# Transformer block: attention, convolution, product-key experts and a gated per-layer embedding

A Trainium2 kernel in Tile, and a series of changes to it. Each change is traced through the code, then its result is given.

The kernel carries 512 tokens, as four blocks of 128, through a normalised mix of attention and gated convolution, a product-key expert layer and a per-layer embedding. `Stream` loads weights ahead and splits those not marked `raw` into F32R high and low halves, which `mm3` multiplies in three TensorE products accumulated in PSUM. Blocks 0 and 1 fetch their expert rows with `indirect_dma_start` steps that `bg` spends as paced background work, while blocks 2 and 3 use a dense loop over 128 expert chunks. Most PSUM tiles come from `bank`, which rotates over the one-buffer tags `b0` to `b7` with a separate counter for each group of tags. Under `tc.manual_schedule()` the work is emitted as written, and Tile supplies the semaphores and hands out slots.

## The inputs

The reference program's inputs, by name, type and shape:

~~~text
x: float32 [1, 512, 2048]
p: float32 [1, 1, 512, 256]
g_mix: float32 [1, 2048]
w_in: float32 [1, 2048, 8704]
g_q: float32 [1, 128]
g_k: float32 [1, 128]
conv_w: float32 [1, 3, 1024]
w_attn_out: float32 [1, 1024, 2048]
w_conv_out: float32 [1, 1024, 2048]
w_out: float32 [1, 2048, 2048]
g_ffn: float32 [1, 2048]
w_peer_q: float32 [1, 2048, 2048]
peer_sub_keys: float32 [1, 8, 2, 128, 128]
peer_u: float32 [1, 16384, 2048]
peer_v: float32 [1, 16384, 2048]
g_ple: float32 [1, 2048]
w_ple: float32 [1, 256, 2048]
w_ple_gate: float32 [1, 2048, 2048]
~~~

## The kernel

This version passes the check below. Parts that the changes do not touch are left out, as marked.

~~~python
from contextlib import ExitStack
import numpy as np
import concourse.bass as bass
import concourse.tile as tile
from concourse import mybir
from concourse._compat import with_exitstack
F32 = mybir.dt.float32
F32R = mybir.dt.float32r
BF16 = mybir.dt.bfloat16
I32 = mybir.dt.int32
U32 = mybir.dt.uint32
AF = mybir.ActivationFunctionType
ALU = mybir.AluOpType
AX = mybir.AxisListType
P = 128
D = 2048
S = 512
NB = S // P
KC = D // P
HD = 128
NQ, NKV = 8, 2
ATTN_W = 1024
KV_W = 256
CONV_W = 1024
OFF_CH = ATTN_W + 2 * KV_W
OFF_CB = OFF_CH + CONV_W
OFF_CC = OFF_CB + CONV_W
OFF_GA = OFF_CC + CONV_W
OFF_GC = OFF_GA + D
W_IN = OFF_GC + D
PH = 8
TOPK = 16
PLE = 256
EPS = 1e-6
GRID_W = 64
NE = 16384
KKY = 2
WSG = 1
BGQ = 2.2
WSR = 8
BGA = 1.0
BGE = 0
LA = 48
BGV = 1.5
WSP = 8
WS0 = 4
BGF = 1.6
EV0 = 2
BG0 = 0.85
BGU = 1.5
BG1 = 2.2
BG2 = 5.0
BGD = 0.93
STEP = 2.45
VB = 7
WSH = 8
LAGC = 8
AHEAD = 3
NACT = 4
NROWS = 4
@with_exitstack
def block_kernel(ctx: ExitStack, tc: tile.TileContext, a, out):
    nc = tc.nc
    ctx.enter_context(tc.manual_schedule())
    def pool(name, bufs=1, **kw):
        return tc.tile_pool(name=name, bufs=bufs, **kw)
    cp = ctx.enter_context(pool("const"))
    wp = ctx.enter_context(pool("wts", side="right"))
    dp = ctx.enter_context(pool("dram", space=bass.MemoryType.DRAM))
    pp = ctx.enter_context(pool("psum", space=bass.MemoryType.PSUM))
    LOW, HIGH = ("b0", "b1", "b2", "b3"), ("b4", "b5", "b6", "b7")
    highs = ExitStack()
    high = [highs.enter_context(pool("psum_high", space=bass.MemoryType.PSUM))]
    every = [LOW + HIGH]
    banks_used = {}
    def bank(name, group=None):
        group = group or every[0]
        i = banks_used[group] = banks_used.get(group, -1) + 1
        tag = group[i % len(group)]
        return (pp if tag in LOW else high[0]).tile([P, 512], F32, name=name, tag=tag, bufs=1)
    class Stream:
        def __init__(self):
            self.items, self.loaded, self.parts, self.halves = [], 0, [], []
            self.used, self.share, self.turn = 0, 0, 0
        def add(self, w, k0, kn, n0, nn, raw=False, tile_of=None):
            self.items.append((w, k0, kn, n0, nn, raw, tile_of))
        def load(self, n=4):
            while self.loaded < len(self.items):
                w, k0, kn, n0, nn, raw, tile_of = self.items[self.loaded]
                if self.loaded >= self.used + getattr(tile_of, "depth", n):
                    break
                t = tile_of() if tile_of else wp.tile([P, kn * nn], F32, name="wraw", tag="wraw", bufs=4)
                src = w(k0, kn, n0, nn)
                if len(src.shape) == 4:
                    nc.sync.dma_start(t.rearrange("p (g k n) -> p g k n", g=src.shape[1], n=nn), src)
                else:
                    nc.sync.dma_start(t.rearrange("p (k n) -> p k n", k=kn), src)
                t = t.rearrange("p (k n) -> p k n", k=kn)
                kp = kn if raw else 512 // nn
                first = len(self.parts)
                for k in range(0, kn, kp):
                    self.parts.append((t[:, k:k + kp, :], raw))
                self.halves.append((first, kp, kn))
                self.loaded += 1
        def split(self, upto):
            for i in range(getattr(self, "done", 0), min(upto + 1, len(self.parts))):
                t, raw = self.parts[i]
                if not raw:
                    sh = [P, t.shape[1], t.shape[2]]
                    h = wp.tile(sh, F32R, name="wh", tag="wh", bufs=4)
                    l = wp.tile(sh, F32R, name="wl", tag="wl", bufs=4)
                    nc.scalar.activation(h, t, AF.Copy)
                    self.turn = self.turn % 8 + self.share
                    (nc.gpsimd if self.turn >= 8 else nc.vector).tensor_sub(l, t, h.bitcast(F32))
                    self.parts[i] = ((h, l), raw)
                self.done = i + 1
        def next(self):
            self.load()
            first, kp, kn = self.halves[self.used]
            self.used += 1
            self.load()
            stream = self
            class Piece:
                def __getitem__(self, j):
                    i = first + j // kp
                    stream.split(i + AHEAD)
                    t, raw = stream.parts[i]
                    if raw:
                        return t[:, j % kp, :]
                    return t[0][:, j % kp, :], t[1][:, j % kp, :]
            return Piece()
    class Ring:
        depth = 4 + 2 * NROWS - 1
        def __init__(self):
            self.i = 0
        def __call__(self):
            i = self.i % (4 + 2 * NROWS)
            self.i += 1
            if i < 4:
                return wp.tile([P, 1024], F32, name="wraw", tag="wraw", bufs=4)
# ... lines 141 to 143 left out
    def laid(name, kn0, nn0, off=0):
        w = a[name]
        def piece(k0, kn, n0, nn):
            j, n = k0 // kn0, kn // kn0
            assert nn == nn0 and (n0 - off) % nn == 0 and n * kn0 == kn and j * kn0 == k0
# ... lines 149 to 160 left out
    w_pg, w_pl = laid("w_ple_gate", 2, 512), laid("w_ple", 2, 512)
    def cols_f(w, kt, n0, raw=False, tile_of=None):
        for k0 in range(0, kt, 4):
            ws.add(w, k0, 4, n0, 256, raw, tile_of)
    def cols_t(w, kt, n0):
        for k0 in range(0, kt, 2):
            ws.add(w, k0, 2, n0, 512)
    for first in (True, False):
# ... lines 169 to 182 left out
        for h in range(PH):
            cols_f(w_pq, KC, 256 * h, first)
    def mm3(ps, ah, al, bh, bl, first, last):
        nc.tensor.matmul(ps, ah, bh, start=first, stop=False)
        nc.tensor.matmul(ps, ah, bl, start=False, stop=False)
        nc.tensor.matmul(ps, al, bh, start=False, stop=last)
    ident = cp.tile([P, P], F32, name="ident")
    nc.gpsimd.memset(ident, 0.0)
    nc.gpsimd.affine_select(out=ident, in_=ident, compare_op=ALU.not_equal, fill=1.0, base=0,
                            pattern=[[-1, P]], channel_multiplier=1)
    def bcast(src, n):
        return bass.AP(tensor=src.tensor, offset=src.offset, ap=[[0, P], [1, n]])
    def rstd_of(ss, n, scale, dst, tmp_pool, nm):
        v = tmp_pool.tile([P, n], F32, name=nm + "v", tag="nt_v")
        r = tmp_pool.tile([P, n], F32, name=nm + "r", tag="nt_r")
        q = tmp_pool.tile([P, n], F32, name=nm + "q", tag="nt_q")
        nc.vector.tensor_scalar(v, ss, scale, EPS, op0=ALU.mult, op1=ALU.add)
        nc.scalar.activation(r, v, AF.Sqrt)
        nc.vector.reciprocal(r, r)
        nc.vector.tensor_mul(q, r, r)
        nc.vector.tensor_mul(q, q, v)
        nc.vector.tensor_scalar(q, q, -0.5, 1.5, op0=ALU.mult, op1=ALU.add)
        nc.vector.tensor_mul(dst, r, q)
    sm = ctx.enter_context(pool("small"))
    def transposed(src, hT, lT, b, nm):
        get = src if callable(src) else lambda q4: src[:, q4 * 512:(q4 + 1) * 512]
        ahead = [get(0), get(1)]
        late = []
        for q4 in range(4):
            s_ = ahead.pop(0)
            ps = bank(nm, LOW + HIGH[:2])
            for j in range(4):
                nc.tensor.transpose(ps[:, j * P:(j + 1) * P], s_[:, j * P:(j + 1) * P], ident)
            if q4 + 2 < 4:
                ahead.append(get(q4 + 2))
            pv = ps.rearrange("p (j t) -> p j t", t=P)
            hs = hT[:, q4 * 4:q4 * 4 + 4, b * P:(b + 1) * P]
            nc.scalar.activation(hs, pv, AF.Copy)
            late.append((lT[:, q4 * 4:q4 * 4 + 4, b * P:(b + 1) * P], pv, hs))
            if q4:
                l, p0_, h0_ = late.pop(0)
                nc.vector.tensor_sub(l, p0_, h0_.bitcast(F32))
        l, p0_, h0_ = late.pop(0)
        nc.vector.tensor_sub(l, p0_, h0_.bitcast(F32))
    def turner(srcs, gain, tile_of, group=None, keep=None):
        scaled = {}
        def scale(q4):
            if q4 < 4:
                cs_ = slice(q4 * 512, (q4 + 1) * 512)
                for i, (x, r, dst, b) in enumerate(srcs):
                    t = scaled[q4, i] = tile_of()
                    nc.vector.scalar_tensor_tensor(t, x[:, cs_], r, gain[:, cs_], op0=ALU.mult, op1=ALU.mult)
                    if keep is not None and i == 0:
                        nc.scalar.activation(keep[:, cs_], t, AF.Copy)
        def turn(q4):
            if q4 < 4:
                pss = []
                for i in range(len(srcs)):
                    t = scaled.pop((q4, i))
                    ps = bank("tq", group)
                    for j in range(4):
                        nc.tensor.transpose(ps[:, j * P:(j + 1) * P], t[:, j * P:(j + 1) * P], ident)
                    pss.append(ps)
                scale(q4 + 2)
                for (x, r, dst, b), ps in zip(srcs, pss):
                    pv = ps.rearrange("p (j t) -> p j t", t=P)
                    d = [y[:, q4 * 4:q4 * 4 + 4, b * P:(b + 1) * P] for y in dst]
                    nc.scalar.activation(d[0], pv, AF.Copy)
                    if len(d) > 1:
                        nc.vector.tensor_sub(d[1], pv, d[0].bitcast(F32))
        scale(0)
        scale(1)
        turn(0)
        return turn
    xv = a["x"][0].rearrange("(b p) d -> b p d", p=P)
    TB = 2 * P
    TR = S - P
    u_t, v_t = a["peer_u"][0], a["peer_v"][0]
    gd = dp.tile([16, P, P, 16], F32, name="gd")
    gad = dp.tile([LA - LAGC, P, TB], F32, name="gad")
    x1d = dp.tile([2, P, D], F32, name="x1d")
    x2d = dp.tile([P, D], F32, name="x2d")
    idxA, gateA, dots, rsA, gp, x2A = {}, {}, {}, {}, [], {}
    def block_tiles(p_, b):
        idxA[b] = p_.tile([P, P], I32, name=f"idx{b}")
        gateA[b] = p_.tile([P, P], F32, name=f"gateA{b}")
        dots[b] = p_.tile([P, P], F32, name=f"dots{b}")
    def rows(nm="rows"):
        return rp.tile([P, D], F32, name=nm, tag="rows", bufs=NROWS)
    tbufs = [4]
    def tmp(shape, dt=F32, nm="t1"):
        return lt.tile([P] + shape, dt, name=nm, tag="t1", bufs=tbufs[0])
    def tA_pair():
        return [lta.tile([P, KC, P], F32R, name="tA" + s, tag="tA" + s) for s in "HL"]
    ssq = sm.tile([P, 4, 4], F32, name="ssq3")
    def square(x, acc):
        junk = sm.tile([P, 512], BF16, name="junk")
        nc.scalar.activation(junk, x, AF.Square, accum_out=acc)
    class Bg:
        def __init__(self):
            self.gens, self.ahead, self.out, self.credit = [], [], 0, 0.0
        def add(self, g):
            self.gens.append(g)
        def fill(self):
            while self.gens:
                s = getattr(self, "held", None) or next(self.gens[0], None)
                self.held = None
                if s is None:
                    self.gens.pop(0)
                elif self.out + s[0] > NROWS:
                    self.held = s
# ... lines 294 to 298 left out
        def settle(self):
            while self.ahead:
                self.step(False)
        def step(self, fill=True):
            if fill:
                self.fill()
# ... lines 305 to 310 left out
            return True
        def __call__(self, us):
            self.credit = min(self.credit + us, 30.0)
            while self.credit > 0 and self.step():
                pass
        def drain(self):
            while self.step():
                pass
    bg = Bg()
    def gather(dst, src, ix):
        nc.gpsimd.indirect_dma_start(out=dst, out_offset=None, in_=src,
                                     in_offset=bass.IndirectOffsetOnAxis(ap=ix, axis=0))
# ... lines 323 to 325 left out
            def issue_h2():
                g.extend([rows("gffn1"), rows("x1")])
                nc.gpsimd.dma_start(g[0], bcast(a["g_ffn"], D))
                nc.gpsimd.dma_start(g[1], x1d[1])
# ... lines 330 to 337 left out
            def issue(k=k, t=t):
                t.append(rows())
                gather(t[0], u_t, idxA[b][:, k:k + 1])
            def consume(k=k, t=t):
                nc.vector.scalar_tensor_tensor(t[0], t[0], 1.0, gp[0], op0=ALU.mult, op1=ALU.mult,
                                               accum_out=dots[b][:, k:k + 1])
            yield 1, STEP, issue, consume
    def v_steps(b):
        def start():
            nc.scalar.activation(dots[b], dots[b], AF.Gelu)
            nc.vector.tensor_mul(dots[b], dots[b], gateA[b])
        for k in range(P):
            t = []
            def issue(k=k, t=t):
                t.append(rows())
                gather(t[0], v_t, idxA[b][:, k:k + 1])
# ... lines 354 to 362 left out
        def issue_x():
            x.append(rows("x2"))
            nc.gpsimd.dma_start(x[0], x1d[b])
# ... lines 366 to 375 left out
    def w_out(srcs, xts, us):
        nb = len(xts)
        ssn = sm.tile([P, nb, 4], F32, name="ssn", tag="ssn")
# ... lines 379 to 393 left out
        ssr = sm.tile([P, nb], F32, name="ssr", tag="ssr")
        rs1 = sm.tile([P, nb], F32, name="rs1", tag="rs1")
# ... lines 396 to 398 left out
    def load_gffn(t):
        nc.sync.dma_start(t, bcast(a["g_ffn"], D))
        return t
    io16 = cp.tile([P, TOPK], BF16, name="io16")
    nc.gpsimd.iota(io16, pattern=[[1, TOPK]], base=0, channel_multiplier=0,
                   allow_small_or_imprecise_dtypes=True)
    io128 = cp.tile([P, P], F32, name="io128")
    nc.gpsimd.iota(io128, pattern=[[1, P]], base=0, channel_multiplier=0,
                   allow_small_or_imprecise_dtypes=True)
    def load_keys(kt):
        nc.sync.dma_start(kt, a["peer_keys_cols"])
        return kt.rearrange("p (q t) -> p q t", t=P)
# ... lines 411 to 421 left out
    class Sel:
        def __init__(self, nb):
            self.nb = nb
            self.tv = lt.tile([P, nb, PH, TOPK], F32, name="tv", tag=f"tv{nb}")
            self.ij = [lt.tile([P, nb, P], F32, name=f"ij{s}", tag=f"ij{s}{nb}") for s in range(2)]
            self.gate = lt.tile([P, nb, P], F32, name="gate", tag=f"gate{nb}")
        def head(self, h, hp):
            nb, tv = self.nb, self.tv
            def t_(shape, dt, n, bufs=1):
                return lt.tile([P, nb] + shape, dt, name=n, tag=n, bufs=bufs)
            sv = t_([2, TOPK], F32, "sv")
            si = t_([2, TOPK], U32, "si")
            z = t_([2, P], F32, "z")
            rows_ = [[(hp[:, b, s, :], z[:, b, s, :], sv[:, b, s, :], si[:, b, s, :]) for b in range(nb)]
                     for s in range(2)]
            for r in (rows_ if nb > 1 else [rows_[0] + rows_[1]]):
                top16(r)
                yield
            sif = t_([2, TOPK], BF16, "sif")
            cand = t_([100], F32, "cand")
            z2 = lt.tile([P, nb, 100], F32, name="z2", tag="z")
            tp = t_([3, TOPK], U32, "tp")
            for lo, hi, a0, a1, w in ((0, 48, 0, 3, 16), (48, 100, 3, 16, 4)):
                sh = [P, nb, a1 - a0, w]
                nc.vector.tensor_tensor(cand[:, :, lo:hi].rearrange("p n (a b) -> p n a b", b=w),
                                        sv[:, :, 0, a0:a1, None].to_broadcast(sh),
                                        sv[:, :, 1, None, 0:w].to_broadcast(sh), op=ALU.add)
            nc.vector.tensor_copy(sif, si)
            top16([(cand[:, b], z2[:, b], tv[:, b, h, :], tp[:, b, 0, :]) for b in range(nb)])
            yield
            nc.vector.tensor_single_scalar(tp[:, :, 1], tp[:, :, 0], 4, op=ALU.logical_shift_right)
            nc.vector.tensor_single_scalar(tp[:, :, 2], tp[:, :, 0], 2, op=ALU.logical_shift_right)
            pf = t_([3, TOPK], F32, "pf")
            nc.vector.tensor_copy(pf, tp)
            ab = t_([2, TOPK], BF16, "ab")
            nc.vector.scalar_tensor_tensor(ab[:, :, 0], pf[:, :, 2], -9.0, pf[:, :, 1], op0=ALU.add, op1=ALU.max)
            nc.vector.tensor_scalar(pf[:, :, 1], ab[:, :, 0], 12.0, 36.0, op0=ALU.mult, op1=ALU.min)
            nc.vector.scalar_tensor_tensor(pf[:, :, 2], ab[:, :, 0], 4.0, pf[:, :, 1], op0=ALU.mult, op1=ALU.add)
            nc.vector.tensor_sub(ab[:, :, 1], pf[:, :, 0], pf[:, :, 2])
            eqs = [t_([TOPK, TOPK], BF16, "eq", 2) for _ in range(2)]
            sh = [P, nb, TOPK, TOPK]
            wide = [ab[:, :, s, :, None].to_broadcast(sh) for s in range(2)]
            if nb > 1:
                for s, eq in enumerate(eqs):
                    nc.scalar.activation(eq, wide[s], AF.Copy)
                yield
                wide = eqs
            for s, eq in enumerate(eqs):
                nc.vector.tensor_tensor(eq, wide[s], io16[:, None, None, :].to_broadcast(sh), op=ALU.is_equal)
                nc.vector.tensor_tensor(eq, eq, sif[:, :, s, None, :].to_broadcast(sh), op=ALU.mult)
                nc.vector.reduce_sum(self.ij[s][:, :, h * TOPK:(h + 1) * TOPK], eq, axis=AX.X)
                if s == 0:
                    yield
        def finish(self):
            nb = self.nb
            tvv = self.tv.rearrange("p b h k -> p (b h) k")
            gv = self.gate.rearrange("p b (h k) -> p (b h) k", k=TOPK)
            nc.vector.tensor_tensor(gv, tvv, tvv[:, :, 0:1].to_broadcast([P, nb * PH, TOPK]), op=ALU.subtract)
            gf = self.gate.rearrange("p b n -> p (b n)")
            nc.scalar.activation(gf, gf, AF.Exp)
            gs = lt.tile([P, nb * PH], F32, name="gs", tag="gs")
            nc.vector.reduce_sum(gs, gv, axis=AX.X)
            nc.vector.reciprocal(gs, gs)
            nc.vector.tensor_mul(gv, gv, gs[:, :, None].to_broadcast([P, nb * PH, TOPK]))
    HB, hpB = 10, {}
    def scores(h, psA, psB, sel, blk):
        qA = tmp([256], nm="qa")
        nc.scalar.activation(qA, psA[:, :256], AF.Copy)
        hp = lt.tile([P, 1, 2, P], F32, name="hp", tag="hp", bufs=2)
        if psB:
            qB = lt.tile([P, 2, TB], F32, name="qb", tag="h2B", bufs=HB)
            hpB[h] = lt.tile([P, 2, 2, P], F32, name="hpB", tag="h2B", bufs=HB)
            for s in range(2):
                nc.scalar.activation(qB[:, s, :], psB[s][:, :TB], AF.Copy)
        yield
        pt = bank("qt", ("b3",))
        for s in range(2):
            nc.tensor.transpose(pt[:, s * P:(s + 1) * P], qA[:, s * P:(s + 1) * P], ident)
        qt = tmp([256], nm="qt")
        nc.scalar.activation(qt, pt[:, :256], AF.Copy)
        if psB:
            pk = bank("ks", ("b3",))
            for b in range(2):
                for s in range(2):
                    i = b * 2 + s
                    nc.tensor.matmul(pk[:, i * P:(i + 1) * P], qB[:, s, b * P:(b + 1) * P], keysT[:, 2 * h + s, :],
                                     start=True, stop=True)
            nc.scalar.activation(hpB[h].rearrange("p b s n -> p (b s n)"), pk, AF.Copy)
        yield
        pk = bank("ks", ("b3",))
        for s in range(2):
            nc.tensor.matmul(pk[:, s * P:(s + 1) * P], qt[:, s * P:(s + 1) * P], keysT[:, 2 * h + s, :],
                             start=True, stop=True)
        nc.scalar.activation(hp[:, 0].rearrange("p s n -> p (s n)"), pk[:, :256], AF.Copy)
        yield
        yield from sel.head(h, hp)
        hs = slice(h * TOPK, (h + 1) * TOPK)
        i, j = (x[:, 0, hs] for x in sel.ij)
        nc.vector.scalar_tensor_tensor(i, i, 128.0, j, op0=ALU.mult, op1=ALU.add)
        nc.vector.tensor_copy(idxA[blk][:, hs], i)
        bg.add(u_steps(blk, h))
    def peer_q(tA, tB, sel, blk, us, before=None):
        run = []
        def advance():
            for g in list(run):
                if next(g, 0) == 0:
                    run.remove(g)
        for h in range(PH):
            psA = bank("qA", ("b0",) if tB else ("b0", "b1"))
            psB = [bank("qB", (t,)) for t in ("b1", "b2")] if tB else None
            for k4 in range(4):
                if h == 0 and before:
                    before(k4)
                w = ws.next()
                for j in range(4):
                    k = k4 * 4 + j
                    f, e = k == 0, k == KC - 1
                    if len(tA) == 1:
                        nc.tensor.matmul(psA[:, :256], tA[0][:, k, :], w[j], start=f, stop=e)
                    else:
                        mm3(psA[:, :256], tA[0][:, k, :], tA[1][:, k, :], *w[j], f, e)
                    if tB:
                        for s in range(2):
                            ns = slice(s * P, (s + 1) * P)
                            mm3(psB[s][:, :TB], w[j][0][:, ns], w[j][1][:, ns], tB[0][:, k, :], tB[1][:, k, :], f, e)
                advance()
                bg(us)
            run.append(scores(h, psA, psB, sel, blk))
            advance()
        def rest():
            while run:
                advance()
                yield 3.0
        return rest()
    def finish_A(b, sel):
        sel.finish()
        nc.vector.tensor_copy(gateA[b], sel.gate[:, 0, :])
        bg.add(v_steps(b))
# ... lines 560 to 564 left out
    hR = [actp.tile([P, KC, TR], F32R, name="hR" + s) for s in "HL"]
# ... lines 566 to 569 left out
    HW_ = P + 2
    x1_0 = fp.tile([P, D], F32, name="x1_0")
    h0 = [fp.tile([P, KC, P], F32R, name="h0" + s) for s in "HL"]
    conv0 = [fp.tile([P, 8, P], F32R, name="conv0" + s) for s in "HL"]
    attn0 = [fp.tile([P, 8, P], F32R, name="attn0" + s) for s in "HL"]
    kT = ap_.tile([P, NKV, S], F32, name="kT")
    vsb = ap_.tile([P, NB, KV_W], F32, name="vsb")
    cosT = ap_.tile([P, NB, HD], F32, name="cosT")
    sinT = ap_.tile([P, NB, HD], F32, name="sinT")
    gqk = ap_.tile([P, 2, HD], F32, name="gqk")
    cwT = ap_.tile([P, 24], F32, name="cwT")
    halo = ap_.tile([P, 8], F32, name="halo")
    def h_of(b):
        return (h0, 0) if b == 0 else (hR, (b - 1) * P)
    def tokens_by_512(blocks, us=0, also=None, group=None):
        pss = [bank("qkv", group) for _ in blocks]
        for kt in range(8):
            w = ws.next()
            for j in range(2):
                k = kt * 2 + j
                for ps, b in zip(pss, blocks):
                    (xh, xl), t0 = h_of(b)
                    mm3(ps, xh[:, k, t0:t0 + P], xl[:, k, t0:t0 + P], w[j][0], w[j][1], k == 0, k == KC - 1)
            if also:
                also()
            bg(us)
        return pss
    with pool("p0", side="right") as p0:
        gmix = p0.tile([P, D], F32, name="gmix")
        xs = [x1_0] + [rows("x0") for _ in range(NB - 1)]
        for b in range(NB):
            if b:
                nc.sync.dma_start(xs[b], xv[b])
            else:
# ... lines 604 to 606 left out
                warm = sm.tile([P, 1], F32, name="warm", tag="rs0", bufs=4)
# ... lines 608 to 617 left out
        crow = p0.tile([24, P], F32, name="crow")
        nc.sync.dma_start(crow, a["conv_w"][0].rearrange("k (c p) -> (k c) p", p=P))
        def rms_x(b):
            sq = p0.tile([P, D], BF16, name="sq0")
            ss = sm.tile([P, 2], F32, name="ss0", bufs=2)
            rs = sm.tile([P, 1], F32, name="rs0", bufs=4)
            n = 2 if b == 0 else 1
            for x in range(n):
                cs_ = slice(x * (D // n), (x + 1) * (D // n))
                nc.scalar.activation(sq[:, cs_], xs[b][:, cs_], AF.Square, accum_out=ss[:, x:x + 1])
            if n == 2:
                nc.vector.tensor_add(ss[:, :1], ss[:, :1], ss[:, 1:])
            rstd_of(ss[:, :1], 1, 1.0 / D, rs, sm, "n0")
            return rs
        def scale_x(b, rs, eng):
            hb = rows("hb") if b == 0 else xs[b]
            if b == 0:
                for q in range(4):
                    cs_ = slice(q * 512, (q + 1) * 512)
                    eng.scalar_tensor_tensor(hb[:, cs_], xs[b][:, cs_], rs, gmix[:, cs_], op0=ALU.mult, op1=ALU.mult)
            elif eng is nc.gpsimd:
                eng.tensor_scalar_mul(hb, xs[b], rs)
                eng.tensor_mul(hb, hb, gmix)
            else:
                eng.scalar_tensor_tensor(hb, xs[b], rs, gmix, op0=ALU.mult, op1=ALU.mult)
            return hb
        def turn_x(b, hb):
            (hH, hL), t0 = h_of(b)
            transposed(hb, hH, hL, t0 // P, "tp0")
# ... lines 647 to 649 left out
        r2 = rms_x(2)
        hb2 = scale_x(2, r2, nc.gpsimd)
        turn_x(1, hb1)
        ws.split(2)
        hb3 = scale_x(3, rms_x(3), nc.gpsimd)
        qps = tokens_by_512([0], group=HIGH[2:])
        turn_x(2, hb2)
        qps += tokens_by_512([0], group=HIGH[2:])
        turn_x(3, hb3)
        ps = bank("cw", LOW)
        nc.tensor.transpose(ps[:, :24], crow, ident[:24, :24])
        nc.vector.tensor_copy(cwT, ps[:, :24])
    h0fs = ExitStack()
    h0f = h0fs.enter_context(pool("h0f", side="right")).tile([P, KC, HW_], F32, name="h0f")
    for c in range(0, KC, 4):
        cs_ = slice(c, c + 4)
        nc.gpsimd.tensor_add(h0f[:, cs_, :P], h0[0][:, cs_, :].bitcast(F32), h0[1][:, cs_, :].bitcast(F32))
    nc.gpsimd.tensor_add(h0f[:, :, P:], hR[0][:, :, :HW_ - P].bitcast(F32), hR[1][:, :, :HW_ - P].bitcast(F32))
    def norm_rope(qp, x, nb, nh, b0, gi):
        n = nb * nh
        ss = sm.tile([P, n], F32, name="ssq", tag="ssq")
        rs = sm.tile([P, n], F32, name="rsq", tag="rsq")
        xf = x.rearrange("p b h d -> p (b h d)")
        x3 = x.rearrange("p b h d -> p (b h) d")
        r = qp.tile([P, nb, nh, HD], F32, name="rot", tag="t1")
# ... lines 675 to 691 left out
        yield
    def turned(parts, dst):
        ps = bank("qkt", att_banks[0])
        n = len(parts)
# ... lines 696 to 700 left out
    def att_steps(qT, nq):
        with pool("soft", side="right") as sp:
            PT, prev, avq = {}, [], []
            def finish(h, b, pr):
                ps = bank("ptt", att_banks[0])
                for j in range(4):
                    nc.tensor.transpose(ps[:, j * P:(j + 1) * P], pr[:, j * P:(j + 1) * P], ident)
                if b == 0:
                    PT[h] = sp.tile([P, 4, nq * P], F32, name="PT", bufs=2)
                nc.scalar.activation(PT[h][:, :, b * P:(b + 1) * P],
                                     ps.rearrange("p (j t) -> p j t", t=P), AF.Copy)
                if b == nq - 1:
                    avq.append(h)
# ... lines 714 to 720 left out
            for h in range(NQ):
                for b in range(nq):
# ... lines 723 to 726 left out
                    mx = sm.tile([P, 1], F32, name="mx", bufs=2)
                    sum_ = sm.tile([P, 1], F32, name="sum", bufs=2)
                    pr = sp.tile([P, S], F32, name="pr", bufs=3)
# ... lines 730 to 742 left out
            yield
    def conv_bank(tiles, x, nt, nm, us):
        ps = bank(nm, conv_banks[0])[:, :nt]
        for k0 in (0, 8):
# ... lines 747 to 756 left out
    def conv_steps(x, nt, out_, us):
        no = out_[0].shape[2]
        with pool("cv") as cv:
            for c in range(8):
                got = []
                yield from conv_bank(got, x, nt, "ch", us)
                u = cv.tile([P, nt], F32, name="chs", bufs=2)
# ... lines 764 to 766 left out
                o = cv.tile([P, no], F32, name="cvo", bufs=2)
# ... lines 768 to 781 left out
                nc.vector.tensor_sub(out_[1][:, c, :], o, out_[0][:, c, :].bitcast(F32))
    def side_by_side(main, other, every, us):
        live = True
        for i, _ in enumerate(main):
# ... lines 786 to 790 left out
    def att0():
        with pool("qk0", side="right") as qp:
            qk = qp.tile([P, 1, NQ, HD], F32, name="qk")
            kk = qp.tile([P, NB, NKV, HD], F32, name="kk")
# ... lines 795 to 812 left out
    qT0 = fp.tile([P, NQ, P], F32, name="qT0")
# ... lines 814 to 816 left out
    h0fs.close()
    def attn_parts(qT, dst):
        for c in range(0, NQ, 2):
            nc.scalar.activation(dst[0][:, c:c + 2, :], qT[:, c:c + 2, :], AF.Copy)
            nc.vector.tensor_sub(dst[1][:, c:c + 2, :], qT[:, c:c + 2, :], dst[0][:, c:c + 2, :].bitcast(F32))
# ... lines 822 to 864 left out
    gp.append(gps.enter_context(pool("psum_rows", space=bass.MemoryType.PSUM)).tile([P, D], F32, name="gp"))
    tA = [lt.tile([P, KC, P], F32, name="tA", tag="tAH")]
    turn = turner([(x1_0, rs[:, 0:1], tA, 0)], gffn, lambda: lt.tile([P, 512], F32, name="h2T", bufs=3),
# ... lines 868 to 882 left out
    convR = [mp.tile([P, 8, TR], F32R, name="convR" + s) for s in "HL"]
    qts = ExitStack()
    qT = qts.enter_context(pool("qT", side="right")).tile([P, NQ, TR], F32, name="qT")
    def att_rest():
        with pool("qk", side="right") as qp:
            qk = qp.tile([P, NB - 1, NQ, HD], F32, name="qk")
# ... lines 889 to 906 left out
    attnR = [mb.tile([P, NQ, TR], F32R, name="attnR" + s) for s in "HL"]
# ... lines 908 to 912 left out
    mrg = mrs.enter_context(pool("mrg", side="right")).tile([P, KC, TR], F32, name="mrg")
    with pool("mix2") as m2:
        for p_ in range(8):
            sg = {}
            for nm, xh, xl, kt in (("ga", hH, hL, KC), ("gc", hH, hL, KC), ("ya", attnH, attnL, 8),
# ... lines 918 to 928 left out
                for n in range(2):
# ... lines 930 to 933 left out
                    elif nm == "gc":
                        sg["gc", n] = m2.tile([P, TR], F32, name="sgc", bufs=2)
# ... lines 936 to 946 left out
    accB = [ac.tile([P, D], F32, name=f"accB{b}") for b in range(2)]
    block_tiles(ac, 1)
    ring = ac.tile([P, 9, TB], F32, name="ring")
    mns = ExitStack()
    mn = mns.enter_context(pool("main"))
    picks = mn.tile([P, 4, TB], F32, name="picks")
    pickT = [picks[:, i, :] for i in range(4)]
    def tB_pair():
        return [mn.tile([P, KC, TB], F32R, name="tB" + s, tag="tB" + s) for s in "HL"]
    lts = ExitStack()
    lta = lts.enter_context(pool("tA"))
    x1_1 = lta.tile([P, D], F32, name="x1_1")
    mA, mB = tA_pair(), tB_pair()
    for c in range(0, KC, 2):
        for dst, t0 in ((mA, 0), (mB, P)):
# ... lines 962 to 964 left out
            nc.vector.tensor_sub(dst[1][:, c:c + 2, :], t, h.bitcast(F32))
    mrs.close()
    tbufs[0] = 3
    lt = lts.enter_context(pool("late", side="right"))
    nc.sync.dma_start(x1_1, xv[1])
    for b in range(2):
        nc.sync.dma_start(accB[b], xv[2 + b])
    gffn = load_gffn(ring[:, :8, :].rearrange("p c t -> p (c t)"))
    keysT = load_keys(lt.tile([P, D], F32, name="keysT", tag="k8"))
    rs = w_out([(mA[0], mA[1], 0), (mB[0], mB[1], 0), (mB[0], mB[1], P)], [x1_1] + accB, BG1)
    nc.sync.dma_start(x1d[1], x1_1)
    tA, tB = tA_pair(), tB_pair()
    rsA[1] = rs[:, 0:1]
    turn = turner([(accB[0], rs[:, 1:2], tB, 0), (accB[1], rs[:, 2:3], tB, 1), (x1_1, rs[:, 0:1], tA, 0)], gffn,
                  lambda: lt.tile([P, 512], F32, name="h2B", tag="h2B", bufs=HB))
    for q in range(1, 4):
        turn(q)
    sel, selB = Sel(1), Sel(2)
    ws.share = WSH
    sel_rest = peer_q(tA, tB, sel, 1, BG2)
    dns = ExitStack()
    def prepare():
        nonlocal dn
        yield from sel_rest
        finish_A(1, sel)
        yield 1.5
        for h in range(PH):
            for _ in selB.head(h, hpB[h]):
                yield 2.5
        selB.finish()
        yield 3.0
        for b in range(2):
            ps = bank("pkt", ("b2",))
            for i, t in enumerate((selB.ij[0], selB.ij[1], selB.gate)):
                nc.tensor.transpose(ps[:, i * P:(i + 1) * P], t[:, b, :], ident)
            for i in range(3):
                nc.scalar.activation(pickT[i][:, b * P:(b + 1) * P], ps[:, i * P:(i + 1) * P], AF.Copy)
        nc.scalar.mul(pickT[3], pickT[0], -1.0)
        lts.close()
        dn = dns.enter_context(pool("dense"))
        yield 1.0
        def one_hots(t0):
            oj = dn.tile([P, 4, P], F32, name="oj", tag="vraw", bufs=4)
            oi = dn.tile([P, 4, P], F32, name="oi", tag="vh" if t0 % 8 else "vl", bufs=VB)
            for i in range(NACT):
                nc.scalar.activation(oi[:, i, :], io128, AF.Abs, bias=pickT[3][:, t0 + i:t0 + i + 1])
            for i in range(NACT):
                nc.scalar.activation(oi[:, i, :], oi[:, i, :], AF.Relu, bias=pickT[2][:, t0 + i:t0 + i + 1],
                                     scale=-4.0)
            nc.vector.tensor_tensor(oj, pickT[1][:, t0:t0 + 4, None].to_broadcast([P, 4, P]),
                                    io128[:, None, :].to_broadcast([P, 4, P]), op=ALU.is_equal)
            for i in range(NACT, 4):
                t = slice(t0 + i, t0 + i + 1)
                nc.vector.tensor_scalar(
                    oi[:, i, :], io128, pickT[0][:, t], pickT[2][:, t], op0=ALU.is_equal, op1=ALU.mult)
            return oj, oi
        nxt = [one_hots(4 * i) for i in range(3)]
        for tg in range(16):
            st = dn.tile([P, P, 16], F32, name="Gst", tag="G", bufs=2)
            for q in range(4):
                t0 = tg * 16 + q * 4
                oj, oi = nxt.pop(0)
                if t0 + 12 < TB:
                    nxt.append(one_hots(t0 + 12))
                ps = bank("Gp", ("b2", "b3"))
                for i in range(4):
                    nc.tensor.matmul(ps[:, i * P:(i + 1) * P], oj[:, i, :], oi[:, i, :], start=True, stop=True)
                nc.scalar.activation(st[:, :, q * 4:q * 4 + 4].rearrange("p i t -> p t i"),
                                     ps.rearrange("p (t i) -> p t i", t=4), AF.Copy)
                yield 0.8
            nc.scalar.dma_start(gd[tg], st)
    dn = None
    NCH = NE // P
    LAG = LAGC
    uq, ga, hidp, gt = {}, {}, {}, {}
    uraw, vraw, vspl = {}, {}, {}
    def load_u(c):
        for s in range(2):
            t = wp.tile([P, D // 2], F32, name="uraw", tag="wraw", bufs=4)
            nc.sync.dma_start(t, a["peer_u_cols"][c, :, s * 1024:(s + 1) * 1024])
            uraw[c, s] = t.rearrange("p (k e) -> p k e", e=P)
    def load_v(p_, q):
        t = dn.tile([P, 2, 512], F32, name="vraw", tag="vraw", bufs=4)
        nc.sync.dma_start(t, a["peer_v_tiles"][p_, q].rearrange("p (c d) -> p c d", c=2))
        vraw[p_, q] = t
    def split_v(p_, q, parts):
        t = vraw[p_, q]
        for i in parts:
            h = dn.tile([P, 512], F32R, name="vh", tag="vh", bufs=VB)
            l = dn.tile([P, 512], F32R, name="vl", tag="vl", bufs=VB)
# ... lines 1055 to 1057 left out
    def load_G(g8):
        t = dn.tile([P, 16, 8, 16], F32, name="G", tag="G", bufs=2)
# ... lines 1060 to 1062 left out
    def split_u(c, q):
        t = uraw[c, q // 2][:, q % 2 * 4:q % 2 * 4 + 4, :]
        h = wp.tile([P, 4, P], F32R, name="uh", tag="wh", bufs=4)
        l = wp.tile([P, 4, P], F32R, name="ul", tag="wl", bufs=4)
# ... lines 1067 to 1074 left out
    def hid_of(c):
        i = c % 2
        if i == 0:
            hidp[c // 2] = [dn.tile([P, 2, TB], F32R, name="hid" + s, tag="hid" + s, bufs=4) for s in "HL"]
# ... lines 1079 to 1089 left out
    def load_ga(c):
        nc.sync.dma_start(picks[:, c % 4, :], gad[c])
# ... lines 1092 to 1106 left out
    def add_up():
        while sums:
            square(*sums.pop(0))
        while full:
            q, tb, v, last = full.pop()
            o = accB[tb][:, q * 512:(q + 1) * 512]
            nc.vector.tensor_add(o, v, o)
            if last:
                sums.append((o, ssq[:, tb, q:q + 1]))
# ... lines 1116 to 1130 left out
    SP = LA - LAG
# ... lines 1132 to 1150 left out
    for c in range(NCH + LAG):
# ... lines 1152 to 1181 left out
        for q in range(4):
# ... lines 1183 to 1186 left out
            if c < LA:
                dve += BGD
                while dve > 0:
                    dve -= next(prep, 100.0)
            if q % 2 == 1 and c >= LA:
                v_step(2 * (c - LAG) + q // 2)
            bg((BG0 if c < LA - 5 else BG0 / 3) if c < LA else BGU if c < NCH else BGV / 2)
        if c < NCH:
            t = ring[:, c % 9, :]
# ... lines 1196 to 1199 left out
                ga[c] = t
    add_up()
    add_up()
    bg.drain()
    x2A[0] = rows("x2")
    nc.sync.dma_start(x2A[0], x2d)
    dns.close()
    mns.close()
    gps.close()
    high[0] = ctx.enter_context(pool("psum_last", space=bass.MemoryType.PSUM))
    ws = Stream()
    for n in range(4):
        cols_t(w_pg, KC, n * 512)
        cols_t(w_pl, 2, n * 512)
    ov = out[0].rearrange("(b p) d -> b p d", p=P)
    ws.share = WSP
    lp = ctx.enter_context(pool("ple"))
    x2 = [x2A[0], x2A[1]] + accB
    ws.load()
    pT = [lp.tile([P, 2, S], F32R, name=nm) for nm in ("pTH", "pTL")]
    praw = lp.tile([P, 2, S], F32, name="praw")
    nc.sync.dma_start(praw, a["p_cols"].rearrange("p (j t) -> p j t", t=S))
    nc.scalar.activation(pT[0], praw, AF.Copy)
    nc.gpsimd.tensor_sub(pT[1], praw, pT[0].bitcast(F32))
    def embed(blocks, ws, kn, ssq):
        nb = len(blocks)
        zH, zL = (lp.tile([P, KC, S], F32R, name=nm, tag=nm) for nm in ("zH", "zL"))
        ss = sm.tile([P, nb], F32, name="ss3", tag="ss3")
        rs = sm.tile([P, nb], F32, name="rs3", tag="rs3")
        nc.vector.reduce_sum(ss, ssq, axis=AX.X)
        rstd_of(ss, nb, 1.0 / D, rs, sm, "n3")
        turn = turner([(x2[b], rs[:, i:i + 1], (zH, zL), i) for i, b in enumerate(blocks)], gple,
                      lambda: lp.tile([P, 512], F32, name="h3", bufs=9), HIGH)
        for n in range(4):
            ns = slice(n * 512, (n + 1) * 512)
            gts = [bank("gt", LOW) for _ in blocks]
            for k0 in range(0, KC, kn):
                if n == 0 and k0 % 4 == 0:
                    turn(k0 // 4 + 1)
                w = ws.next()
                for j in range(kn):
                    k = k0 + j
                    for i in range(nb):
                        bs = slice(i * P, (i + 1) * P)
                        mm3(gts[i], zH[:, k, bs], zL[:, k, bs], *w[j], k == 0, k == KC - 1)
            pw = [bank("pw", HIGH) for _ in blocks]
            w = ws.next()
            for j in range(2):
                for i, b in enumerate(blocks):
                    bs = slice(b * P, (b + 1) * P)
                    mm3(pw[i], pT[0][:, j, bs], pT[1][:, j, bs], w[j][0], w[j][1], j == 0, j == 1)
            for i, b in enumerate(blocks):
                sg = lp.tile([P, 512], F32, name="sg3", bufs=3)
                nc.scalar.activation(sg, gts[i], AF.Sigmoid)
                nc.vector.tensor_mul(sg, pw[i], sg)
                nc.vector.tensor_add(x2[b][:, ns], x2[b][:, ns], sg)
                nc.sync.dma_start(ov[b][:, ns], x2[b][:, ns])
    embed([2, 3, 0, 1], ws, 2, ssq)
_INS = ["x", "p", "g_mix", "w_in", "g_q", "g_k", "conv_w", "w_attn_out", "w_conv_out", "w_out",
        "g_ffn", "w_peer_q", "peer_sub_keys", "peer_u", "peer_v", "g_ple", "w_ple", "w_ple_gate"]
_FLAT = {"g_mix", "g_q", "g_k", "g_ffn", "g_ple"}
_PIECES = {"w_attn_out": (4, 256), "w_conv_out": (4, 256), "w_out": (2, 512), "w_peer_q": (4, 256),
# ... lines 1262 to 1271 left out
def columns_first(u):
    u = np.asarray(u).reshape(NE // P, P, KC, P)
    return np.ascontiguousarray(u.transpose(0, 3, 2, 1)).reshape(NE // P, P, D)
def pieces(w, kn, nn):
    w = np.asarray(w)
    k, n = w.shape
    w = w.reshape(k // (kn * P), kn, P, n // nn, nn)
    return np.ascontiguousarray(w.transpose(3, 0, 2, 1, 4)).reshape(n // nn, k // (kn * P), P, kn * nn)
def kernel(**inputs):
# ... lines 1281 to 1284 left out
    def give(name, v):
        v = np.ascontiguousarray(v)
        arrays[f"in_{name}_dram"] = v
        aps[name] = nc.dram_tensor(f"in_{name}_dram", v.shape, mybir.dt.from_np(v.dtype),
# ... lines 1289 to 1310 left out
    out = nc.dram_tensor("out_dram", (1, S, D), F32, kind="ExternalOutput").ap()
# ... lines 1312 to 1316 left out
~~~

## The check

Each version is built for the chip and then run in the instruction-level simulator with its race detector on. The run must end, and the outputs must be finite and agree with the reference within bounds. A version can fail by a data race (a PSUM bank conflict among them), a semaphore race, a deadlock, NaN or inf, wrong values, a read of memory that it has not written, or a refusal by the build. The simulator fills memory that was never written with NaN and refuses most reads of bytes that still belong to an earlier tile. Tile gives a tile its slot at its first write; tiles of one tag take their slots in the order in which the code first writes them, while other ready work may be reordered; a deadlock over slots is found when the kernel is built.

## Change 1, to the kernel above

~~~diff
--- before.py
+++ after.py
@@ -40,23 +40,23 @@
 WSR = 8
 BGA = 1.0
 BGE = 0
-LA = 48
+LA = 24
 BGV = 1.5
 WSP = 8
 WS0 = 4
 BGF = 1.6
 EV0 = 2
-BG0 = 0.85
+BG0 = 1.2
 BGU = 1.5
 BG1 = 2.2
-BG2 = 5.0
-BGD = 0.93
+BG2 = 1.5
+BGD = 1.7
 STEP = 2.45
 VB = 7
 WSH = 8
 LAGC = 8
 AHEAD = 3
-NACT = 4
+NACT = 1
 NROWS = 4
 @with_exitstack
 def block_kernel(ctx: ExitStack, tc: tile.TileContext, a, out):
@@ -210,7 +210,7 @@
         late = []
         for q4 in range(4):
             s_ = ahead.pop(0)
-            ps = bank(nm, LOW + HIGH[:2])
+            ps = bank(nm)
             for j in range(4):
                 nc.tensor.transpose(ps[:, j * P:(j + 1) * P], s_[:, j * P:(j + 1) * P], ident)
             if q4 + 2 < 4:
@@ -276,7 +276,7 @@
         return [lta.tile([P, KC, P], F32R, name="tA" + s, tag="tA" + s) for s in "HL"]
     ssq = sm.tile([P, 4, 4], F32, name="ssq3")
     def square(x, acc):
-        junk = sm.tile([P, 512], BF16, name="junk")
+        junk = wp.tile([P, 512], F32, name="junk", tag="wl", bufs=4)
         nc.scalar.activation(junk, x, AF.Square, accum_out=acc)
     class Bg:
         def __init__(self):
@@ -422,9 +422,9 @@
     class Sel:
         def __init__(self, nb):
             self.nb = nb
-            self.tv = lt.tile([P, nb, PH, TOPK], F32, name="tv", tag=f"tv{nb}")
-            self.ij = [lt.tile([P, nb, P], F32, name=f"ij{s}", tag=f"ij{s}{nb}") for s in range(2)]
-            self.gate = lt.tile([P, nb, P], F32, name="gate", tag=f"gate{nb}")
+            self.tv = lt.tile([P, nb, PH, TOPK], F32, name="tv", tag="tv")
+            self.ij = [lt.tile([P, nb, P], F32, name=f"ij{s}", tag=f"ij{s}") for s in range(2)]
+            self.gate = lt.tile([P, nb, P], F32, name="gate", tag="gate")
         def head(self, h, hp):
             nb, tv = self.nb, self.tv
             def t_(shape, dt, n, bufs=1):
@@ -483,14 +483,12 @@
             nc.vector.reduce_sum(gs, gv, axis=AX.X)
             nc.vector.reciprocal(gs, gs)
             nc.vector.tensor_mul(gv, gv, gs[:, :, None].to_broadcast([P, nb * PH, TOPK]))
-    HB, hpB = 10, {}
     def scores(h, psA, psB, sel, blk):
         qA = tmp([256], nm="qa")
         nc.scalar.activation(qA, psA[:, :256], AF.Copy)
-        hp = lt.tile([P, 1, 2, P], F32, name="hp", tag="hp", bufs=2)
+        hp = lt.tile([P, sel.nb, 2, P], F32, name="hp", tag="hp", bufs=2)
         if psB:
-            qB = lt.tile([P, 2, TB], F32, name="qb", tag="h2B", bufs=HB)
-            hpB[h] = lt.tile([P, 2, 2, P], F32, name="hpB", tag="h2B", bufs=HB)
+            qB = lt.tile([P, 2, TB], F32, name="qb", tag="h2B", bufs=6)
             for s in range(2):
                 nc.scalar.activation(qB[:, s, :], psB[s][:, :TB], AF.Copy)
         yield
@@ -506,7 +504,7 @@
                     i = b * 2 + s
                     nc.tensor.matmul(pk[:, i * P:(i + 1) * P], qB[:, s, b * P:(b + 1) * P], keysT[:, 2 * h + s, :],
                                      start=True, stop=True)
-            nc.scalar.activation(hpB[h].rearrange("p b s n -> p (b s n)"), pk, AF.Copy)
+            nc.scalar.activation(hp[:, 1:].rearrange("p b s n -> p (b s n)"), pk, AF.Copy)
         yield
         pk = bank("ks", ("b3",))
         for s in range(2):
@@ -652,11 +650,11 @@
         turn_x(1, hb1)
         ws.split(2)
         hb3 = scale_x(3, rms_x(3), nc.gpsimd)
-        qps = tokens_by_512([0], group=HIGH[2:])
+        qps = tokens_by_512([0])
         turn_x(2, hb2)
-        qps += tokens_by_512([0], group=HIGH[2:])
+        qps += tokens_by_512([0])
         turn_x(3, hb3)
-        ps = bank("cw", LOW)
+        ps = bank("cw")
         nc.tensor.transpose(ps[:, :24], crow, ident[:24, :24])
         nc.vector.tensor_copy(cwT, ps[:, :24])
     h0fs = ExitStack()
@@ -976,10 +974,10 @@
     tA, tB = tA_pair(), tB_pair()
     rsA[1] = rs[:, 0:1]
     turn = turner([(accB[0], rs[:, 1:2], tB, 0), (accB[1], rs[:, 2:3], tB, 1), (x1_1, rs[:, 0:1], tA, 0)], gffn,
-                  lambda: lt.tile([P, 512], F32, name="h2B", tag="h2B", bufs=HB))
+                  lambda: lt.tile([P, 512], F32, name="h2B", tag="h2B", bufs=6))
     for q in range(1, 4):
         turn(q)
-    sel, selB = Sel(1), Sel(2)
+    sel = Sel(3)
     ws.share = WSH
     sel_rest = peer_q(tA, tB, sel, 1, BG2)
     dns = ExitStack()
@@ -987,16 +985,11 @@
         nonlocal dn
         yield from sel_rest
         finish_A(1, sel)
-        yield 1.5
-        for h in range(PH):
-            for _ in selB.head(h, hpB[h]):
-                yield 2.5
-        selB.finish()
         yield 3.0
         for b in range(2):
             ps = bank("pkt", ("b2",))
-            for i, t in enumerate((selB.ij[0], selB.ij[1], selB.gate)):
-                nc.tensor.transpose(ps[:, i * P:(i + 1) * P], t[:, b, :], ident)
+            for i, t in enumerate((sel.ij[0], sel.ij[1], sel.gate)):
+                nc.tensor.transpose(ps[:, i * P:(i + 1) * P], t[:, 1 + b, :], ident)
             for i in range(3):
                 nc.scalar.activation(pickT[i][:, b * P:(b + 1) * P], ps[:, i * P:(i + 1) * P], AF.Copy)
         nc.scalar.mul(pickT[3], pickT[0], -1.0)
@@ -1015,7 +1008,7 @@
                                     io128[:, None, :].to_broadcast([P, 4, P]), op=ALU.is_equal)
             for i in range(NACT, 4):
                 t = slice(t0 + i, t0 + i + 1)
-                nc.vector.tensor_scalar(
+                (nc.gpsimd if i == NACT else nc.vector).tensor_scalar(
                     oi[:, i, :], io128, pickT[0][:, t], pickT[2][:, t], op0=ALU.is_equal, op1=ALU.mult)
             return oj, oi
         nxt = [one_hots(4 * i) for i in range(3)]
@@ -1031,7 +1024,7 @@
                     nc.tensor.matmul(ps[:, i * P:(i + 1) * P], oj[:, i, :], oi[:, i, :], start=True, stop=True)
                 nc.scalar.activation(st[:, :, q * 4:q * 4 + 4].rearrange("p i t -> p t i"),
                                      ps.rearrange("p (t i) -> p t i", t=4), AF.Copy)
-                yield 0.8
+                yield 1.3
             nc.scalar.dma_start(gd[tg], st)
     dn = None
     NCH = NE // P
~~~

The change retunes the constants, replaces `Sel(1)` and `Sel(2)` with `Sel(3)`, gives one one-hot column to GpSimd, lets `transposed`, `qps` and `cw` share one rotation of eight PSUM banks, and moves `junk` to `wl`. Two things are to be checked: whether no bank holding `qps` is needed again before its readers can run, and whether each `junk` obtains a `wl` slot without a circular wait.

`bank` keeps one counter per group, and every bank tag has `bufs=1`. With no group named, `transposed`, both `tokens_by_512([0])` calls and `cw` share the key `LOW + HIGH`. After the first `qps` tile come four requests from `turn_x(2, hb2)`, one from the second `qps`, then those of `turn_x(3, hb3)`. Its third, at `q4 == 2`, is the eighth, so it returns to the first `qps` bank. Counting four tiles each for blocks 0 and 1 before it, that bank is `b0`.

No line up to there reads `qps`. Only ScalarE and VectorE can read PSUM, and the Trainium skill's "PSUM — Partial Sum Buffer" calls their queues strict FIFO. A ScalarE reader stands behind that quarter's `nc.scalar.activation(hs, pv, AF.Copy)`, a VectorE reader behind its `tensor_sub`. Both need the transposes, the transposes need `b0`, and `b0` needs the reader.

`junk` must now share `wl`, which one chunk's four `ul` tiles can fill. Its printed caller, `add_up`, serves the later main loop, so the bank is met first.

Verdict: it deadlocks.

Result: the version deadlocked.

~~~text
DeadlockException: Deadlock detected!
Tile tp0_586 (needed by I-587, InstMatmult from kernel.py::215) is waiting for a slot of tag 'b0' of pool 'psum' (bufs=1); all of that tag's slots are held by qkv_287.
Tile wraw_677 (needed by I-678, InstDMACopy from kernel.py::97) is waiting for a slot of tag 'wraw' (without tag= or offset=, a tile's tag is its name) of pool 'wts' (bufs=4); all of that tag's slots are held by wraw_525, wraw_541, wraw_557, wraw_643.
If the tiles on a line above must be live at the same time, raise bufs= for their tag or give some of them another tag.
  line 1305, in kernel: with tile.TileContext(nc) as tc:
~~~

## Change 2, to the kernel above

~~~diff
--- before.py
+++ after.py
@@ -40,23 +40,23 @@
 WSR = 8
 BGA = 1.0
 BGE = 0
-LA = 48
+LA = 24
 BGV = 1.5
 WSP = 8
 WS0 = 4
 BGF = 1.6
 EV0 = 2
-BG0 = 0.85
+BG0 = 1.2
 BGU = 1.5
 BG1 = 2.2
-BG2 = 5.0
-BGD = 0.93
+BG2 = 1.5
+BGD = 1.7
 STEP = 2.45
 VB = 7
 WSH = 8
 LAGC = 8
 AHEAD = 3
-NACT = 4
+NACT = 1
 NROWS = 4
 @with_exitstack
 def block_kernel(ctx: ExitStack, tc: tile.TileContext, a, out):
@@ -210,7 +210,7 @@
         late = []
         for q4 in range(4):
             s_ = ahead.pop(0)
-            ps = bank(nm, LOW + HIGH[:2])
+            ps = bank(nm)
             for j in range(4):
                 nc.tensor.transpose(ps[:, j * P:(j + 1) * P], s_[:, j * P:(j + 1) * P], ident)
             if q4 + 2 < 4:
@@ -422,9 +422,9 @@
     class Sel:
         def __init__(self, nb):
             self.nb = nb
-            self.tv = lt.tile([P, nb, PH, TOPK], F32, name="tv", tag=f"tv{nb}")
-            self.ij = [lt.tile([P, nb, P], F32, name=f"ij{s}", tag=f"ij{s}{nb}") for s in range(2)]
-            self.gate = lt.tile([P, nb, P], F32, name="gate", tag=f"gate{nb}")
+            self.tv = lt.tile([P, nb, PH, TOPK], F32, name="tv", tag="tv")
+            self.ij = [lt.tile([P, nb, P], F32, name=f"ij{s}", tag=f"ij{s}") for s in range(2)]
+            self.gate = lt.tile([P, nb, P], F32, name="gate", tag="gate")
         def head(self, h, hp):
             nb, tv = self.nb, self.tv
             def t_(shape, dt, n, bufs=1):
@@ -483,14 +483,12 @@
             nc.vector.reduce_sum(gs, gv, axis=AX.X)
             nc.vector.reciprocal(gs, gs)
             nc.vector.tensor_mul(gv, gv, gs[:, :, None].to_broadcast([P, nb * PH, TOPK]))
-    HB, hpB = 10, {}
     def scores(h, psA, psB, sel, blk):
         qA = tmp([256], nm="qa")
         nc.scalar.activation(qA, psA[:, :256], AF.Copy)
-        hp = lt.tile([P, 1, 2, P], F32, name="hp", tag="hp", bufs=2)
+        hp = lt.tile([P, sel.nb, 2, P], F32, name="hp", tag="hp", bufs=2)
         if psB:
-            qB = lt.tile([P, 2, TB], F32, name="qb", tag="h2B", bufs=HB)
-            hpB[h] = lt.tile([P, 2, 2, P], F32, name="hpB", tag="h2B", bufs=HB)
+            qB = lt.tile([P, 2, TB], F32, name="qb", tag="h2B", bufs=6)
             for s in range(2):
                 nc.scalar.activation(qB[:, s, :], psB[s][:, :TB], AF.Copy)
         yield
@@ -506,7 +504,7 @@
                     i = b * 2 + s
                     nc.tensor.matmul(pk[:, i * P:(i + 1) * P], qB[:, s, b * P:(b + 1) * P], keysT[:, 2 * h + s, :],
                                      start=True, stop=True)
-            nc.scalar.activation(hpB[h].rearrange("p b s n -> p (b s n)"), pk, AF.Copy)
+            nc.scalar.activation(hp[:, 1:].rearrange("p b s n -> p (b s n)"), pk, AF.Copy)
         yield
         pk = bank("ks", ("b3",))
         for s in range(2):
@@ -976,10 +974,10 @@
     tA, tB = tA_pair(), tB_pair()
     rsA[1] = rs[:, 0:1]
     turn = turner([(accB[0], rs[:, 1:2], tB, 0), (accB[1], rs[:, 2:3], tB, 1), (x1_1, rs[:, 0:1], tA, 0)], gffn,
-                  lambda: lt.tile([P, 512], F32, name="h2B", tag="h2B", bufs=HB))
+                  lambda: lt.tile([P, 512], F32, name="h2B", tag="h2B", bufs=6))
     for q in range(1, 4):
         turn(q)
-    sel, selB = Sel(1), Sel(2)
+    sel = Sel(3)
     ws.share = WSH
     sel_rest = peer_q(tA, tB, sel, 1, BG2)
     dns = ExitStack()
@@ -987,16 +985,11 @@
         nonlocal dn
         yield from sel_rest
         finish_A(1, sel)
-        yield 1.5
-        for h in range(PH):
-            for _ in selB.head(h, hpB[h]):
-                yield 2.5
-        selB.finish()
         yield 3.0
         for b in range(2):
             ps = bank("pkt", ("b2",))
-            for i, t in enumerate((selB.ij[0], selB.ij[1], selB.gate)):
-                nc.tensor.transpose(ps[:, i * P:(i + 1) * P], t[:, b, :], ident)
+            for i, t in enumerate((sel.ij[0], sel.ij[1], sel.gate)):
+                nc.tensor.transpose(ps[:, i * P:(i + 1) * P], t[:, 1 + b, :], ident)
             for i in range(3):
                 nc.scalar.activation(pickT[i][:, b * P:(b + 1) * P], ps[:, i * P:(i + 1) * P], AF.Copy)
         nc.scalar.mul(pickT[3], pickT[0], -1.0)
@@ -1015,7 +1008,7 @@
                                     io128[:, None, :].to_broadcast([P, 4, P]), op=ALU.is_equal)
             for i in range(NACT, 4):
                 t = slice(t0 + i, t0 + i + 1)
-                nc.vector.tensor_scalar(
+                (nc.gpsimd if i == NACT else nc.vector).tensor_scalar(
                     oi[:, i, :], io128, pickT[0][:, t], pickT[2][:, t], op0=ALU.is_equal, op1=ALU.mult)
             return oj, oi
         nxt = [one_hots(4 * i) for i in range(3)]
@@ -1031,7 +1024,7 @@
                     nc.tensor.matmul(ps[:, i * P:(i + 1) * P], oj[:, i, :], oi[:, i, :], start=True, stop=True)
                 nc.scalar.activation(st[:, :, q * 4:q * 4 + 4].rearrange("p i t -> p t i"),
                                      ps.rearrange("p (t i) -> p t i", t=4), AF.Copy)
-                yield 0.8
+                yield 1.3
             nc.scalar.dma_start(gd[tg], st)
     dn = None
     NCH = NE // P
~~~

The change retunes the constants, replaces `Sel(1)` and `Sel(2)` with `Sel(3)`, gives one one-hot column to GpSimd, and lets `transposed` rotate over all eight PSUM banks while `qps` keeps `HIGH[2:]`. Two things are to be checked: whether `transposed` never needs `b6` or `b7` before the readers of `qps` can run, and whether `prepare` finishes writing `gd` before chunk `LA` needs it.

Each `transposed` call asks for four tiles, and its group `LOW + HIGH` has eight tags of one buffer each. `qps` has its own counter over `HIGH[2:]`, so its first tile takes `b6`. After it, `turn_x(2, hb2)` and `turn_x(3, hb3)` make eight requests in a row and visit every tag once. Counted from block 0, block 2 takes `b0` to `b3` and block 3 takes `b4`, `b5`, `b6`, `b7`; its third tile needs `b6`.

No line before that reads `qps`, so `b6` is still held. A reader must be on ScalarE or VectorE, strict FIFO queues by the Trainium skill's "PSUM — Partial Sum Buffer". There it stands behind the third quarter's `nc.scalar.activation(hs, pv, AF.Copy)` or its `tensor_sub`. Those wait for the transposes, the transposes for `b6`, and `b6` for the reader: a closed circle.

`prepare` is no obstacle: 24 chunks of four quarters at `BGD = 1.7` give 163.2 of credit, while its yields total 24.0 + 3.0 + 1.0 + 83.2 = 111.2. It lies behind the transposes of that third quarter, which never start.

Verdict: it deadlocks.

Result: the version deadlocked.

~~~text
DeadlockException: Deadlock detected!
Tile tp0_586 (needed by I-587, InstMatmult from kernel.py::215) is waiting for a slot of tag 'b6' of pool 'psum_high' (bufs=1); all of that tag's slots are held by qkv_287.
Tile wraw_677 (needed by I-678, InstDMACopy from kernel.py::97) is waiting for a slot of tag 'wraw' (without tag= or offset=, a tile's tag is its name) of pool 'wts' (bufs=4); all of that tag's slots are held by wraw_525, wraw_541, wraw_557, wraw_643.
If the tiles on a line above must be live at the same time, raise bufs= for their tag or give some of them another tag.
  line 1305, in kernel: with tile.TileContext(nc) as tc:
~~~

## Change 3, to the kernel above

~~~diff
--- before.py
+++ after.py
@@ -40,23 +40,23 @@
 WSR = 8
 BGA = 1.0
 BGE = 0
-LA = 48
+LA = 24
 BGV = 1.5
 WSP = 8
 WS0 = 4
 BGF = 1.6
 EV0 = 2
-BG0 = 0.85
+BG0 = 1.2
 BGU = 1.5
 BG1 = 2.2
-BG2 = 5.0
-BGD = 0.93
+BG2 = 1.5
+BGD = 1.7
 STEP = 2.45
 VB = 7
 WSH = 8
 LAGC = 8
 AHEAD = 3
-NACT = 4
+NACT = 1
 NROWS = 4
 @with_exitstack
 def block_kernel(ctx: ExitStack, tc: tile.TileContext, a, out):
@@ -422,9 +422,9 @@
     class Sel:
         def __init__(self, nb):
             self.nb = nb
-            self.tv = lt.tile([P, nb, PH, TOPK], F32, name="tv", tag=f"tv{nb}")
-            self.ij = [lt.tile([P, nb, P], F32, name=f"ij{s}", tag=f"ij{s}{nb}") for s in range(2)]
-            self.gate = lt.tile([P, nb, P], F32, name="gate", tag=f"gate{nb}")
+            self.tv = lt.tile([P, nb, PH, TOPK], F32, name="tv", tag="tv")
+            self.ij = [lt.tile([P, nb, P], F32, name=f"ij{s}", tag=f"ij{s}") for s in range(2)]
+            self.gate = lt.tile([P, nb, P], F32, name="gate", tag="gate")
         def head(self, h, hp):
             nb, tv = self.nb, self.tv
             def t_(shape, dt, n, bufs=1):
@@ -483,14 +483,12 @@
             nc.vector.reduce_sum(gs, gv, axis=AX.X)
             nc.vector.reciprocal(gs, gs)
             nc.vector.tensor_mul(gv, gv, gs[:, :, None].to_broadcast([P, nb * PH, TOPK]))
-    HB, hpB = 10, {}
     def scores(h, psA, psB, sel, blk):
         qA = tmp([256], nm="qa")
         nc.scalar.activation(qA, psA[:, :256], AF.Copy)
-        hp = lt.tile([P, 1, 2, P], F32, name="hp", tag="hp", bufs=2)
+        hp = lt.tile([P, sel.nb, 2, P], F32, name="hp", tag="hp", bufs=2)
         if psB:
-            qB = lt.tile([P, 2, TB], F32, name="qb", tag="h2B", bufs=HB)
-            hpB[h] = lt.tile([P, 2, 2, P], F32, name="hpB", tag="h2B", bufs=HB)
+            qB = lt.tile([P, 2, TB], F32, name="qb", tag="h2B", bufs=6)
             for s in range(2):
                 nc.scalar.activation(qB[:, s, :], psB[s][:, :TB], AF.Copy)
         yield
@@ -506,7 +504,7 @@
                     i = b * 2 + s
                     nc.tensor.matmul(pk[:, i * P:(i + 1) * P], qB[:, s, b * P:(b + 1) * P], keysT[:, 2 * h + s, :],
                                      start=True, stop=True)
-            nc.scalar.activation(hpB[h].rearrange("p b s n -> p (b s n)"), pk, AF.Copy)
+            nc.scalar.activation(hp[:, 1:].rearrange("p b s n -> p (b s n)"), pk, AF.Copy)
         yield
         pk = bank("ks", ("b3",))
         for s in range(2):
@@ -976,10 +974,10 @@
     tA, tB = tA_pair(), tB_pair()
     rsA[1] = rs[:, 0:1]
     turn = turner([(accB[0], rs[:, 1:2], tB, 0), (accB[1], rs[:, 2:3], tB, 1), (x1_1, rs[:, 0:1], tA, 0)], gffn,
-                  lambda: lt.tile([P, 512], F32, name="h2B", tag="h2B", bufs=HB))
+                  lambda: lt.tile([P, 512], F32, name="h2B", tag="h2B", bufs=6))
     for q in range(1, 4):
         turn(q)
-    sel, selB = Sel(1), Sel(2)
+    sel = Sel(3)
     ws.share = WSH
     sel_rest = peer_q(tA, tB, sel, 1, BG2)
     dns = ExitStack()
@@ -987,16 +985,11 @@
         nonlocal dn
         yield from sel_rest
         finish_A(1, sel)
-        yield 1.5
-        for h in range(PH):
-            for _ in selB.head(h, hpB[h]):
-                yield 2.5
-        selB.finish()
         yield 3.0
         for b in range(2):
             ps = bank("pkt", ("b2",))
-            for i, t in enumerate((selB.ij[0], selB.ij[1], selB.gate)):
-                nc.tensor.transpose(ps[:, i * P:(i + 1) * P], t[:, b, :], ident)
+            for i, t in enumerate((sel.ij[0], sel.ij[1], sel.gate)):
+                nc.tensor.transpose(ps[:, i * P:(i + 1) * P], t[:, 1 + b, :], ident)
             for i in range(3):
                 nc.scalar.activation(pickT[i][:, b * P:(b + 1) * P], ps[:, i * P:(i + 1) * P], AF.Copy)
         nc.scalar.mul(pickT[3], pickT[0], -1.0)
@@ -1015,7 +1008,7 @@
                                     io128[:, None, :].to_broadcast([P, 4, P]), op=ALU.is_equal)
             for i in range(NACT, 4):
                 t = slice(t0 + i, t0 + i + 1)
-                nc.vector.tensor_scalar(
+                (nc.gpsimd if i == NACT else nc.vector).tensor_scalar(
                     oi[:, i, :], io128, pickT[0][:, t], pickT[2][:, t], op0=ALU.is_equal, op1=ALU.mult)
             return oj, oi
         nxt = [one_hots(4 * i) for i in range(3)]
@@ -1031,7 +1024,7 @@
                     nc.tensor.matmul(ps[:, i * P:(i + 1) * P], oj[:, i, :], oi[:, i, :], start=True, stop=True)
                 nc.scalar.activation(st[:, :, q * 4:q * 4 + 4].rearrange("p i t -> p t i"),
                                      ps.rearrange("p (t i) -> p t i", t=4), AF.Copy)
-                yield 0.8
+                yield 1.3
             nc.scalar.dma_start(gd[tg], st)
     dn = None
     NCH = NE // P
~~~

The change halves `LA`, retunes the pacing constants, selects for three blocks together through `Sel(3)`, cuts `h2B` to six slots, and gives one one-hot column to GpSimd. Two things are to be checked: whether six `h2B` slots cover the tiles of `turner` and every `qB`, and whether `prepare` opens `dn` and finishes writing `gd` before the main loop needs them.

`turner` has three sources, so `scale(0)` and `scale(1)` write six `h2B` tiles. Each `turn(q4)` emits the transposes that read three of them before `scale(q4 + 2)` writes three more, so six slots hold exactly two quarters. After `turn(3)` all twelve tiles have their readers. Each head then writes one `qB` on its first `advance()` and reads it in the `ks` matmuls on its second. Heads start five advances apart, so one `qB` is live at a time.

`scores` yields three times and `sel.head` five with `nb` of 3, so a head ends on its ninth advance. The last head has had one when `rest` begins, which leaves eight yields of 3.0, or 24.0. `prepare` adds 3.0, then opens `dn`, then yields 1.0 and 64 times 1.3, for 111.2 in all.

Each quarter below `LA` adds 1.7. Four `next(prep, None)` calls before the loop already cover 12.0 of this, so credit passes the remaining 15.0 in the ninth quarter, at `c` of 2, which opens `dn`; it passes 99.2 in the 59th, at `c` of 14, which issues the last `gd[tg]` store. The printed `v_step` call requires `c >= LA`, which is 24. The kernel above opens `dn` at `c` of 29 and issues its last store at 43, which is 19 and five chunks before its `LA` of 48. Here they come 22 and ten chunks before `LA`, so the room grows, and Tile orders reads of `gd` after those stores.

Verdict: it passes the check.

Result: the version passed the check.
